# A change to a kernel

A Trainium2 kernel in raw Bass. Each change is traced through the code before it is run; then its result is given, and at the end why.

## The inputs

From the reference program:

~~~python
D_MODEL = 1024
BATCH = 1
SEQ = 256
DEPTH = 2
ATT_HEADS = 4
ATT_HEAD_DIM = 64
ATT_WIDTH = ATT_HEADS * ATT_HEAD_DIM
DILATED_PATTERNS = ((128, 1), (512, 4), (2048, 16))
POOL_WINDOWS = (2, 4, 8, 16)
POOL_GROUP_DIM = 64
POOL_WIDTH = len(POOL_WINDOWS) * POOL_GROUP_DIM
DN_HEADS = 4
DN_HEAD_DIM = 128
DN_WIDTH = DN_HEADS * DN_HEAD_DIM
DN_CONV = 4
DN_CHUNK = 64
MIX_WIDTH = ATT_WIDTH + POOL_WIDTH + DN_WIDTH
IN_SPLITS = (ATT_WIDTH, ATT_WIDTH, ATT_WIDTH, POOL_WIDTH,
             DN_WIDTH, DN_WIDTH, DN_WIDTH, DN_WIDTH, DN_HEADS, DN_HEADS)
IN_WIDTH = sum(IN_SPLITS)
D_FF = 2816
ROPE_THETA = 10000.0
EPS = 1e-6
kernel_name = "hybrid_dilated_pool_deltanet_macaron"
_drawn_inputs = setup_inputs
def setup_inputs(seed: int = 0) -> dict:
    key = jax.random.key(seed)
    ks = jax.random.split(key, 24)
    nrm = lambda kk, shape, fan_in: jax.random.normal(kk, shape, jnp.float32) * (fan_in ** -0.5)
    gain = lambda kk, shape: 1.0 + 0.05 * jax.random.normal(kk, shape, jnp.float32)
    L = DEPTH
    x = jax.random.normal(ks[0], (BATCH, SEQ, D_MODEL), jnp.float32)
    positions = jnp.broadcast_to(jnp.arange(SEQ, dtype=jnp.int32), (BATCH, SEQ))
    dt = jnp.exp(jax.random.uniform(ks[12], (L, DN_HEADS), jnp.float32,
                                    math.log(1e-3), math.log(1e-1)))
    dt_bias = dt + jnp.log(-jnp.expm1(-dt))
    a_log = jnp.log(jax.random.uniform(ks[11], (L, DN_HEADS), jnp.float32, 1.0, 16.0))
    return {
        "x": x,
        "positions": positions,
        "ffn1_norm": gain(ks[1], (L, D_MODEL)),
        "ffn1_w_gate": nrm(ks[2], (L, D_MODEL, D_FF), D_MODEL),
        "ffn1_w_up": nrm(ks[3], (L, D_MODEL, D_FF), D_MODEL),
        "ffn1_w_down": nrm(ks[4], (L, D_FF, D_MODEL), D_FF),
        "mix_norm": gain(ks[5], (L, D_MODEL)),
        "w_in": nrm(ks[6], (L, D_MODEL, IN_WIDTH), D_MODEL),
        "pool_w": nrm(ks[7], (L, len(POOL_WINDOWS), POOL_GROUP_DIM, POOL_GROUP_DIM), POOL_GROUP_DIM),
        "pool_scale": gain(ks[8], (L, POOL_WIDTH)),
        "dn_conv_w": nrm(ks[9], (L, DN_CONV, 3 * DN_WIDTH), DN_CONV),
        "dn_a_log": a_log,
        "dn_dt_bias": dt_bias,
        "dn_out_norm": gain(ks[13], (L, DN_HEAD_DIM)),
        "w_out": nrm(ks[14], (L, MIX_WIDTH, D_MODEL), MIX_WIDTH),
        "ffn2_norm": gain(ks[15], (L, D_MODEL)),
        "ffn2_w_gate": nrm(ks[16], (L, D_MODEL, D_FF), D_MODEL),
        "ffn2_w_up": nrm(ks[17], (L, D_MODEL, D_FF), D_MODEL),
        "ffn2_w_down": nrm(ks[18], (L, D_FF, D_MODEL), D_FF),
        "final_norm": gain(ks[19], (D_MODEL,)),
    }
def setup_inputs(seed=0):
    import zlib
    import numpy as np
    out = dict(_drawn_inputs(seed))
    spreads = {}
    factors = {}
    for name, (base, spread) in spreads.items():
        noise = np.random.default_rng([zlib.crc32(name.encode()), seed]).standard_normal(out[name].shape)
        drawn = base * np.exp(spread * noise) if base else spread * noise
        out[name] = jnp.asarray(drawn.astype(out[name].dtype))
    for name, factor in factors.items():
        out[name] = (out[name] * factor).astype(out[name].dtype)
    return out
~~~

## The kernel

This version passes the check below. Parts that the changes do not touch are left out, as marked.

~~~python
import math
from contextlib import ExitStack
import numpy as np
import concourse.bass as bass
from concourse import mybir
F32 = mybir.dt.float32
F32R = mybir.dt.float32r
I32 = mybir.dt.int32
ALU = mybir.AluOpType
ACT = mybir.ActivationFunctionType
AX = mybir.AxisListType
P = 128
D_MODEL = 1024
SEQ = 256
# ... lines 15 to 17 left out
HALVES = SEQ // P
KT = D_MODEL // P
# ... lines 20 to 25 left out
    layer, n = layer + n // 3, n % 3
# ... lines 27 to 34 left out
DN_HEADS = 4
DN_SCALE = 128 ** -0.5
TAPS = 4
UNITS = HALVES * DN_HEADS
ROPE_THETA = 10000.0
COL_AQ, COL_DQ, COL_DK, COL_DV, COL_DZ, IN_WIDTH = 0, 1024, 1536, 2048, 2560, 3080
GATES = 2 * DN_HEADS
SLOTS = 6
OUT_PIECES = KT
OUT_ORDER = (2, 3, 0, 1, 4, 5, 6, 7)
POS_GATES, POS_QK, POS_V, POS_Z, POS_LATE, FIRST_OUT = 6, 7, 15, 19, 23, 25
ATT_EARLY = 6
ATT_BANKS = (0, 1, 2, 0, 1, 2, 2, 3)
MIX_SLOTS = [0, 1, 3, 4, 2, 5] * 3 + [0, 1, 3, 4, 2, 0, 1] + [5, 3, 4, 2, 0, 1, 5, 2]
MIX_PIECES = len(MIX_SLOTS)
assert MIX_PIECES == FIRST_OUT + OUT_PIECES
FFN_PIECES = 3 * TILES
LAYER_PIECES = 2 * FFN_PIECES + MIX_PIECES
MIX_BASE = FFN_PIECES
# ... lines 54 to 60 left out
def mix_occupant(i):
    for q in range(i - 1, -1, -1):
        if MIX_SLOTS[q] == MIX_SLOTS[i]:
            return q
# ... lines 65 to 75 stand in the diff
C_FIRST = C_ONES + P
# ... lines 77 to 83 stand in the diff
C_END = C_GATE + 2 * DN_HEADS
R_CONV = 0
# ... lines 86 to 88 left out
def constants():
    c = np.zeros((P, C_END), np.float32)
    r, k = np.arange(P)[:, None], np.arange(P)[None, :]
# ... lines 92 to 99 stand in the diff
        c[:, C_LEVEL + n * EVEN:C_LEVEL + (n + 1) * EVEN] = full.reshape(P, -1, 2, s)[:, :, 0, :].reshape(P, EVEN)
    c[:, C_GATE:C_GATE + GATES] = r % GATES == np.arange(GATES)[None, :]
    c[:, C_ONES:C_ONES + P] = 1.0
    for n, away in enumerate((0, P, 0)):
        d = away + r - k
        count = np.zeros_like(d)
# ... lines 106 to 111 left out
        at = C_POOL + g * (SEQ + P)
# ... lines 113 to 119 left out
    def __init__(self, sem, per_layer, start=0):
        self.sem, self.per_layer, self.start = sem, per_layer, start
    def at(self, layer, n):
        return self.sem, layer * self.per_layer + n + self.start
def build(nc, x, positions, ffn1_norm, ffn1_w_gate, ffn1_w_up, ffn1_w_down, mix_norm, w_in, pool_w,
# ... lines 125 to 127 left out
    with ctx:
        def sb(name, shape, dt=F32):
            return ctx.enter_context(nc.sbuf_tensor(name, shape, dt))
        def signal(name, per_layer=0, start=0):
            return Signal(ctx.enter_context(nc.semaphore(name)), per_layer, start)
        cst = sb("cst", [P, C_END])
        xr = sb("xr", [P, HALVES, D_MODEL])
        X = sb("X", [P, KT, 2, SEQ], F32R)
        Xh, Xl = X[:, :, 0, :], X[:, :, 1, :]
        raw = sb("raw", [P, SLOTS, D_MODEL])
        Wh = sb("Wh", [P, SLOTS, D_MODEL], F32R)
        Wl = sb("Wl", [P, SLOTS, D_MODEL], F32R)
# ... lines 140 to 171 left out
        dec = sb("dec", [P, UNITS, P])
        grow = sb("grow", [P, UNITS, P])
        arena_at = nc.sbuf_base
        arena = sb("arena", [P, 4 * UNITS * P])
        four = nc.alloc_sbuf_tensor_at("four", [P, 4, UNITS, P], F32, offset=arena_at)
        X0 = nc.alloc_sbuf_tensor_at("X0", [P, KT, 2, SEQ], F32R, offset=arena_at)
# ... lines 178 to 185 stand in the diff
        kT = sb("kT", [P, 2, SEQ])
        pr = sb("pr", [P, 2, 3 * P])
# ... lines 188 to 207 left out
        bank = [ctx.enter_context(nc.psum_tensor(f"bank{i}", [P, NW], F32)) for i in range(8)]
# ... lines 209 to 237 left out
        hi_cast = signal("hi_cast", LAYER_PIECES)
# ... lines 239 to 256 left out
        xs_hi = signal("xs_hi", 4)
        xs_lo = signal("xs_lo", 4)
# ... lines 259 to 277 left out
        proj = signal("proj", 16)
# ... lines 279 to 288 left out
        gates_proj = signal("gates_proj", 1)
# ... lines 290 to 300 left out
        diff_done = signal("diff_done", 2)
# ... lines 302 to 304 left out
        lt_seen = signal("lt_seen", 2)
        at_done = signal("at_done", 4)
# ... lines 307 to 314 stand in the diff
        pm_done = signal("pm_done", 2 * N_LEVELS)
        dd_done = signal("dd_done", 2 * N_LEVELS)
        dt_done = signal("dt_done", 2 * len(LEVELS))
        dt_edge = signal("dt_edge", 4)
# ... lines 319 to 345 left out
        att_in = signal("att_in", 8)
# ... lines 347 to 369 left out
        def cols(ap, layer, first, width=P):
            return ap[layer, :, bass.ds(first, width)].rearrange("(k p) c -> p k c", p=P)
        def piece(t, s):
            return t[:, s, :].rearrange("p (k c) -> p k c", k=KT)
        block = ctx.enter_context(nc.Block())
        @block.sync
        def _(sp):
            for c in range(HALVES):
                sp.dma_start(xr[:, c, :], x[0, c * P:(c + 1) * P, :]).then_inc(x_in[c].sem, 16)
            def load(layer, index, s, src, dst):
                sp.wait_ge(*lo_cast.at(layer, index - SLOTS + 1))
                sp.dma_start(dst, src).then_inc(landed[s].sem, 16)
# ... lines 382 to 388 left out
            def load_ffn(layer, f):
                if f == 1:
                    gate, up, down = FFN[f]
                    for s in (3, 4, 0, 1, 5, 2):
                        t, j = divmod(s, 3)
                        last = max(i for i in range(MIX_PIECES) if MIX_SLOTS[i] == s)
                        sp.wait_ge(*lo_cast.at(layer, MIX_BASE + last + 1))
                        src = (cols(gate, layer, t * P), cols(up, layer, t * P), down[layer, t * P:(t + 1) * P, :])[j]
                        sp.dma_start(raw[:, s, :] if j == 2 else piece(raw, s), src).then_inc(landed[s].sem, 16)
# ... lines 398 to 405 left out
            for layer in range(DEPTH):
                load_ffn(layer, 0)
                for i in range(MIX_PIECES):
                    s, q = MIX_SLOTS[i], mix_occupant(i)
                    sp.wait_ge(*lo_cast.at(layer, MIX_BASE + q + 1 if q >= 0
                                           else FFN_BASE[0] + FFN_PIECES - SLOTS + s + 1))
                    if i < FIRST_OUT:
                        h, j = divmod(i - POS_QK, 2)
                        first = (COL_AQ + i * P if i < POS_GATES else IN_WIDTH - GATES if i == POS_GATES
# ... lines 415 to 417 left out
                        src = cols(w_in, layer, first, width)
                        dst = raw[:, s, 0:KT * width].rearrange("p (k c) -> p k c", k=KT)
                    else:
                        k = OUT_ORDER[i - FIRST_OUT]
                        src, dst = w_out[layer, k * P:(k + 1) * P, :], raw[:, s, :]
                    sp.dma_start(dst, src).then_inc(landed[s].sem, 16)
# ... lines 424 to 433 left out
        def _(pool):
# ... lines 435 to 497 left out
            pool.dma_start(cst[:, C_FIRST:], consts[:, C_FIRST:]).then_inc(masks_in.sem, 16)
            for layer in range(DEPTH):
                ffn(layer, 0)
                for p in range(KT // 2):
                    b = slice(2 * p, 2 * p + 2)
                    pool.wait_ge(*xs_hi.at(layer, p + 1))
                    nc.gpsimd.tensor_tensor(Xl[:, b, :], xs[:, b, :], Xh[:, b, :].bitcast(F32),
                                            ALU.subtract).then_inc(xs_lo.sem, 1)
# ... lines 506 to 513 stand in the diff
                                        ALU.mult).then_inc(tri_g.sem, 1)
                for c in range(HALVES):
                    pool.wait_ge(*lt_raw.at(layer, 2 * c + 2))
                    pool.sem_inc(lt_seen.sem, 1)
                    u = LT[:, 4 * c:4 * c + 4, :]
                    nc.gpsimd.affine_select(out=u, in_=u, compare_op=ALU.not_equal, fill=one, base=0,
# ... lines 520 to 540 left out
        def _(pe):
            for s, n in ((gates_done, 2), (ups_done, 2), (downs_done, 2)):
                pe.sem_inc(s.sem, n)
            def turn_norms():
                pe.wait_ge(norms_in.sem, 16 * 3)
                norms = 3 * DEPTH * KT
                nc.tensor.transpose(bank[7][:, 0:norms], nrm_rows, cst[0:norms, C_IDENT:C_IDENT + norms]).then_inc(
                    norms_turned.sem, 1)
            def turn_params():
                pe.wait_ge(rows_in.sem, 16 * 3)
                for l in range(DEPTH):
                    nc.tensor.transpose(bank[2][:, l * P:l * P + R_END], prm_rows[:, l, :],
                                        cst[0:R_END, C_IDENT:C_IDENT + R_END]).then_inc(prm_turned.sem, 1)
            def three(outp, lh, ll, rh, rl, start, stop):
                nc.tensor.matmul(outp, lh, rh, start=start, stop=False)
                nc.tensor.matmul(outp, lh, rl, start=False, stop=False)
                return nc.tensor.matmul(outp, ll, rh, start=False, stop=stop)
            def column_piece(outp, s, ready=None):
                for k in range(KT):
                    if ready is not None and k % 2 == 0:
                        ready(k // 2)
                    m = three(outp, piece(Wh, s)[:, k, :], piece(Wl, s)[:, k, :], Xh[:, k, :], Xl[:, k, :],
                              k == 0, k == KT - 1)
                return m
            def wide_piece(b, s, layer, index):
                pe.wait_ge(*hi_cast.at(layer, index + 1))
# ... lines 567 to 590 left out
            def first_pair(layer, f, between):
                n, T, base = 2 * f, f * TILES, FFN_BASE[f]
                def half(b, s, i, wait=False):
                    if i == 0:
                        pe.wait_ge(*hi_cast.at(layer, base + s + 1))
# ... lines 596 to 631 left out
            def att_part(layer, j, ks, ready=None):
# ... lines 633 to 635 left out
                s0, s1, t = MIX_SLOTS[pos], MIX_SLOTS[pos + 1], slice(c * P, (c + 1) * P)
                xh, xl = (X0h, X0l) if early else (Xh, Xl)
                pair = slice(s0, s1 + 1, s1 - s0)
# ... lines 639 to 646 left out
            def enter_mixer(layer):
                def ready(i):
                    block_ready(layer, 1, i)
                def split(pos):
                    pe.wait_ge(*lo_cast.at(layer, MIX_BASE + pos + 1))
# ... lines 652 to 738 left out
            def mixer(layer):
                def split(i):
                    pe.wait_ge(*lo_cast.at(layer, MIX_BASE + i + 1))
                pe.wait_ge(masks_in.sem, 16)
                enter_mixer(layer)
                for i in range(8):
                    split(POS_QK + i)
                    if i == 0:
                        pe.wait_ge(*att_read.at(layer, ATT_EARLY))
                    if i == 1:
                        pe.wait_ge(*gates_copied.at(layer, 1))
                    column_piece(bank[i][:, 0:SEQ], MIX_SLOTS[POS_QK + i],
                                 (lambda p: pe.wait_ge(*xs_lo.at(layer, p + 1))) if i == 0 else None).then_inc(proj.sem, 1)
                for h in range(2):
                    split(POS_V + h)
                    pe.wait_ge(*convd.at(layer, 2 + h))
                    column_piece(bank[1 + h][:, 0:SEQ], MIX_SLOTS[POS_V + h]).then_inc(proj.sem, 1)
# ... lines 756 to 770 left out
                for h in (2, 3):
# ... lines 772 to 778 left out
                    column_piece(bank[(5 + h) % 8][:, 0:SEQ], MIX_SLOTS[POS_V + h]).then_inc(proj.sem, 1)
                def z_piece(h):
                    split(POS_Z + h)
                    pe.wait_ge(*ln2.at(layer, 2 + h))
                    column_piece(bank[4 + h][:, 0:SEQ], MIX_SLOTS[POS_Z + h]).then_inc(proj.sem, 1)
# ... lines 784 to 795 left out
                for n in range(4):
# ... lines 797 to 806 left out
                    for j in range(2):
                        c, h = divmod(2 * n + j, DN_HEADS)
                        t = slice(c * P, (c + 1) * P)
# ... lines 810 to 819 stand in the diff
                    for h in range(DN_HEADS):
                        m = nc.tensor.transpose(bank[6 + c][:, h * P:(h + 1) * P], VT[:, h, c * P:(c + 1) * P], ident)
# ... lines 822 to 826 left out
                def turn_qk():
                    pe.wait_ge(*roped.at(layer, 4))
                    for j in range(2):
                        for c in range(HALVES):
                            for pair in range(2):
# ... lines 832 to 856 stand in the diff
                    if n == 0:
                        pe.wait_ge(*d0_done.at(layer, c + 1))
                        pe.wait_ge(*z_act.at(layer, c + 1))
# ... lines 860 to 867 stand in the diff
                def level_d(n, c):
                    pe.wait_ge(*pm_done.at(layer, 2 * n + c + 1))
                    if n == 0:
                        pe.wait_ge(*v_copied.at(layer, c + 1))
# ... lines 872 to 879 stand in the diff
                    pe.wait_ge(*d_done.at(layer, 6 + c + 1))
# ... lines 881 to 935 stand in the diff
                    b = bank[h % 2]
                    if h >= 2:
# ... lines 938 to 977 left out
                def out_quarter(pos, c, n):
                    s, k = MIX_SLOTS[FIRST_OUT + pos], OUT_ORDER[pos]
                    return three(acc[c][n][:, :], Xh[:, k, c * P:(c + 1) * P], Xl[:, k, c * P:(c + 1) * P],
                                 Wh[:, s, n * NW:(n + 1) * NW], Wl[:, s, n * NW:(n + 1) * NW],
                                 pos == 0, pos == KT - 1)
                def out_product(pos):
                    out_ready_for(pos)
                    for c in range(HALVES):
                        for n in range(2):
# ... lines 987 to 992 stand in the diff
                m.then_inc(vn_ps.sem, 1)
# ... lines 994 to 996 left out
                for j in range(2):
                    for a in range(2):
                        g = 2 * j + a
                        at = C_POOL + g * (SEQ + P)
                        u = slice(768 + g * POOL_DIM, 768 + (g + 1) * POOL_DIM)
                        ob = bank[2 + j][a * POOL_DIM:(a + 1) * POOL_DIM, :]
                        nc.tensor.matmul(ob[:, 0:SEQ], big[:, 0, u], cst[:, at:at + SEQ], start=True, stop=False,
                                         skip_group_check=True)
                        m = nc.tensor.matmul(ob[:, P:SEQ], big[:, 1, u], cst[:, at + SEQ:at + SEQ + P],
# ... lines 1006 to 1011 stand in the diff
                m.then_inc(st_ps.sem, 1)
# ... lines 1013 to 1089 left out
        def _(act):
            def hi(s):
                return nc.scalar.activation(Wh[:, s, :], raw[:, s, :], ACT.Copy).then_inc(hi_cast.sem, 1)
            def hi_mix(layer, i):
                s = MIX_SLOTS[i]
                act.wait_ge(landed[s].sem, layer * landed[s].per_layer
                            + 16 * (SLOT_USES_FFN + MIX_SLOTS[:i].count(s) + 1))
                sig, n = mix_free(i)
                act.wait_ge(*sig.at(layer, n))
                if i == POS_GATES:
                    nc.scalar.activation(gate_weights[:, :, 0, :], gate_raw, ACT.Copy).then_inc(hi_cast.sem, 1)
                else:
                    hi(s)
# ... lines 1103 to 1136 left out
            def enter(layer, n):
                first = layer == 0 and n == 0
# ... lines 1139 to 1142 left out
                def split(j):
                    k = SPLIT_ORDER[j]
                    if j % 4 >= 2:
                        act.wait_ge(*xl_done.at(layer, 8 * n + j - 1))
                    nc.scalar.activation((X0h if n == 1 else Xh)[:, k, :], xt(n, k), ACT.Copy,
                                         scale=nrm_all[:, n, layer, k:k + 1]).then_inc(xh_done.sem, 1)
# ... lines 1149 to 1186 left out
            def up_low(layer, f, t, par):
# ... lines 1188 to 1190 left out
                nc.scalar.activation(low[:, 1, par, :], ubank[par][:, SEQ:], ACT.Copy).then_inc(ulow_done.sem, 1)
            def hidden_high(layer, f, t, par):
# ... lines 1193 to 1195 left out
                nc.scalar.activation(aH[:, par, :], hid[:, par, :], ACT.Copy).then_inc(ah_done.sem, 1)
# ... lines 1197 to 1217 left out
            def last_step(layer, f, follow):
# ... lines 1219 to 1226 left out
                nc.scalar.activation(aH[:, 1, 0:P], hid[:, 1, 0:P], ACT.Copy).then_inc(half_ah.sem, 1)
                act.wait_ge(*mul_done.at(layer, (f + 1) * TILES))
                nc.scalar.activation(aH[:, 1, P:], hid[:, 1, P:], ACT.Copy).then_inc(ah_done.sem, 1)
# ... lines 1230 to 1239 left out
            def mixer(layer):
# ... lines 1241 to 1243 left out
                def conv_first(i):
                    col = R_CONV + 3 * 3 * DN_HEADS + tap_row(i)
                    act.wait_ge(*proj.at(layer, i + 1))
# ... lines 1247 to 1264 left out
                def z_silu(h):
                    act.wait_ge(*proj.at(layer, 13 + h))
                    nc.scalar.activation(SZ[:, h, :], bank[(4, 5, 2, 3)[h]][:, 0:SEQ],
                                         ACT.Silu).then_inc(z_act.sem, 1)
                def copy_half(j):
                    g, c = divmod(j, 2)
                    at = slice(2 * g * P, (2 * g + 2) * P)
                    act.wait_ge(*att_in.at(layer, j + 1))
                    src = bank[ATT_BANKS[j]][:, 0:2 * P]
                    if j < ATT_EARLY:
                        act.wait_ge(*rcol_done.at(layer, c + 1))
                        act.wait_ge(*ss_done.at(layer, 8))
                        op = nc.scalar.activation(big[:, c, at], src, ACT.Copy, scale=stat[:, c, 7:8])
                    else:
                        op = nc.scalar.activation(big[:, c, at], src, ACT.Copy)
                    op.then_inc(att_read.sem, 1)
                def scaled_high(p):
                    b = slice(2 * p, 2 * p + 2)
                    act.wait_ge(*xs_raw.at(layer, 2 * p + 2))
                    nc.scalar.activation(Xh[:, b, :], xs[:, b, :], ACT.Copy).then_inc(xs_hi.sem, 1)
# ... lines 1285 to 1288 left out
                copy_half(2)
                hi_mix(layer, 6)
                scaled_high(0)
                scaled_high(1)
                hi_mix(layer, 7)
# ... lines 1294 to 1302 stand in the diff
                act.wait_ge(*prm_set.at(layer, 1))
                for i in range(8):
                    hi_mix(layer, i + 12)
# ... lines 1306 to 1335 left out
                for c in range(HALVES):
                    act.wait_ge(*diff_done.at(layer, c + 1))
# ... lines 1338 to 1340 left out
                z_silu(0)
                z_silu(1)
                for i in range(8, 12):
                    conv_silu(i)
# ... lines 1345 to 1351 stand in the diff
                    nc.scalar.activation(V[:, 4 * c:4 * c + 4, :].rearrange("p u d -> p (u d)"), bank[6 + c][:, :],
                                         ACT.Copy).then_inc(v_copied.sem, 1)
                act.wait_ge(*k_turned.at(layer, 1))
                nc.scalar.activation(Kn.rearrange("p u d -> p (u d)"), bank[0][:, :], ACT.Copy).then_inc(k_copied.sem, 1)
                for n, s in enumerate(LEVELS):
# ... lines 1357 to 1383 stand in the diff
                    nc.scalar.activation(DT[0:HALF, 4 * c:4 * c + 4, HALF:],
                                         bank[6 + c][0:HALF, 0:4 * HALF].rearrange("p (u s) -> p u s", u=4),
                                         ACT.Copy).then_inc(dt_edge.sem, 1)
                copy_half(7)
                for j in range(2):
                    act.wait_ge(*qk_turned.at(layer, j + 1))
                    nc.scalar.activation((qT, kT)[j][:, :, :].rearrange("p a t -> p (a t)"), bank[j][:, :],
                                         ACT.Copy).then_inc(qk_copied.sem, 1)
# ... lines 1392 to 1411 left out
                def copy_weights(h):
                    act.wait_ge(*pr_turned.at(layer, h + 1))
                    nc.scalar.activation(prT[:, h % 2, :], bank[7][:, 0:3 * P], ACT.Copy).then_inc(pr_copied.sem, 1)
                act.wait_ge(*st_ps.at(layer, 1))
                nc.scalar.activation(St.rearrange("p u d -> p (u d)"), bank[7][:, :], ACT.Copy).then_inc(st_done.sem, 1)
# ... lines 1417 to 1419 left out
                nc.scalar.activation(O[:, 0:4, :].rearrange("p u d -> p (u d)"), bank[4][:, :],
                                     ACT.Copy).then_inc(o_done.sem, 1)
                for j in range(2):
                    act.wait_ge(*pool_ps.at(layer, j + 1))
                    nc.scalar.activation(pooled[:, j, :], bank[2 + j][:, 0:SEQ], ACT.Copy).then_inc(pool_copied.sem, 1)
# ... lines 1425 to 1437 left out
                nc.scalar.activation(Xh[:, 0, :], bank[4][:, 0:SEQ], ACT.Copy).then_inc(att_hi.sem, 1)
# ... lines 1439 to 1441 left out
                nc.scalar.activation(Xh[:, 1, :], bank[5][:, 0:SEQ], ACT.Copy).then_inc(att_hi.sem, 1)
                for c in range(HALVES):
                    act.wait_ge(*y_gated.at(layer, c + 1))
                    nc.scalar.activation(Xh[:, 4:8, c * P:(c + 1) * P], Yf[:, 4 * c:4 * c + 4, :],
                                         ACT.Copy).then_inc(y_hi.sem, 1)
                hi_mix(layer, 31)
                hi_mix(layer, 32)
            act.dma_start(cst[:, 0:C_FIRST], consts[:, 0:C_FIRST]).then_inc(consts_in.sem, 16)
# ... lines 1450 to 1479 left out
        def _(dve):
# ... lines 1481 to 1483 left out
            def lo_piece(layer, index, s):
                dve.wait_ge(*hi_cast.at(layer, index + 1))
                lo(s)
            def lo_mix(layer, i):
                lo_piece(layer, MIX_BASE + i, MIX_SLOTS[i])
            def lo_gates(layer):
                dve.wait_ge(*hi_cast.at(layer, MIX_BASE + POS_GATES + 1))
# ... lines 1491 to 1504 left out
            def enter(layer, n, update_quarter=None):
                def split(j):
                    k = SPLIT_ORDER[j]
                    dve.wait_ge(*xh_done.at(layer, 8 * n + j + 1))
                    h, l = (X0h, X0l) if n == 1 else (Xh, Xl)
                    nc.vector.scalar_tensor_tensor(l[:, k, :], xt(n, k), nrm_all[:, n, layer, k:k + 1],
                                                   h[:, k, :].bitcast(F32), ALU.mult, ALU.subtract).then_inc(xl_done.sem, 1)
# ... lines 1512 to 1593 left out
            def step(layer, f, t, par):
                s = 3 * (1 - par)
                def cast(j):
                    dve.wait_ge(*hi_cast.at(layer, t * 3 + (FFN_BASE[f] + 3 + j + 1)))
# ... lines 1598 to 1659 left out
            def mixer(layer):
                def conv_rest(i):
                    src = ([bank[b] for b in range(8)] + [bank[1], bank[2], bank[7], bank[0]])[i]
# ... lines 1663 to 1688 left out
                lo_mix(layer, 4)
                lo_mix(layer, 5)
                take_root(layer, 1)
                dve.wait_ge(*rb_done.at(layer, 2))
# ... lines 1693 to 1704 stand in the diff
                lo_mix(layer, 20)
                conv_rest(8)
                lo_mix(layer, 21)
# ... lines 1708 to 1744 left out
                for c in range(HALVES):
# ... lines 1746 to 1750 left out
                    op.then_inc(diff_done.sem, 1)
                dve.wait_ge(*eg_done.at(layer, 1))
                nc.vector.tensor_scalar(neg_e[:, 0:8], eg[:, 0:8], -1.0, None, ALU.mult).then_inc(neg_eg.sem, 1)
                def unit_gram(n):
# ... lines 1755 to 1758 left out
                    for j in range(2):
                        u = 2 * n + j
                        op = nc.vector.scalar_tensor_tensor(LT[:, u, :], b[:, j, 1, :], beta[:, u:u + 1], dec[:, u, :],
                                                            ALU.mult, ALU.mult)
                    op.then_inc(lt_raw.sem, 1)
                    nc.vector.tensor_tensor(aT[:, 2 * n:2 * n + 2, :], b[:, :, 0, :], dec[:, 2 * n:2 * n + 2, :],
                                            ALU.mult).then_inc(at_done.sem, 1)
# ... lines 1766 to 1783 stand in the diff
                        if n:
                            turn_blocks(n, c)
                        dve.wait_ge(*p_done.at(layer, 2 * n + c + 1))
                        nc.vector.tensor_tensor(PM[:, 4 * c:4 * c + 4, 0:EVEN],
                                                bank[4 + c][:, 0:4 * EVEN].rearrange("p (u t) -> p u t", u=4), mask,
                                                ALU.mult).then_inc(pm_done.sem, 1)
                    lo_mix(layer, POS_LATE + n)
# ... lines 1791 to 1809 stand in the diff
                    u = slice(4 * c, 4 * c + 4)
                    dve.wait_ge(*vn_ps.at(layer, c + 1))
                    nc.vector.tensor_tensor(Vn[:, u, :], bank[(4, 7)[c]][:, :].rearrange("p (u d) -> p u d", u=4),
                                            beta[:, u].unsqueeze(2).broadcast_to([P, 4, P]), ALU.mult).then_inc(vn_done.sem, 1)
# ... lines 1814 to 1864 left out
                nc.vector.tensor_tensor(QS, bank[6][:, :].rearrange("p (u d) -> p u d", u=4),
                                        eg[:, 4:8].unsqueeze(2).broadcast_to([P, 4, P]), ALU.mult).then_inc(qs_done.sem, 1)
# ... lines 1867 to 1874 left out
                for j in range(2):
                    dve.wait_ge(*pool_hi.at(layer, j + 1))
                    nc.vector.scalar_tensor_tensor(Xl[:, 2 + j, :], bank[2 + j][:, 0:SEQ],
                                                   prm[:, R_PSCALE + j:R_PSCALE + j + 1],
                                                   Xh[:, 2 + j, :].bitcast(F32), ALU.mult, ALU.subtract).then_inc(pool_lo.sem, 1)
# ... lines 1880 to 1899 left out
                for c in range(HALVES):
                    dve.wait_ge(*y_hi.at(layer, c + 1))
                    nc.vector.tensor_tensor(Xl[:, 4:8, c * P:(c + 1) * P], Yf[:, 4 * c:4 * c + 4, :],
                                            Xh[:, 4:8, c * P:(c + 1) * P].bitcast(F32), ALU.subtract).then_inc(y_lo.sem, 1)
# ... lines 1904 to 1968 left out
~~~

## The check

Each version is built for the chip and then run in the instruction-level simulator with its race detector on. The run must end, and the outputs must be finite and agree with the reference within bounds. A version can fail by a data race, a semaphore race, a deadlock, NaN or inf, wrong values, a read of memory that it has not written, or a refusal by the build. The simulator fills memory that was never written with NaN and refuses most reads of bytes that still belong to an earlier tile.

## Change 1, to the kernel above

~~~diff
--- before.py
+++ after.py
@@ -65,11 +65,13 @@
     return -1
 LN_EXP, SILU = "natural_log_exp_and_others", "silu_and_others"
 LEVELS = (2, 4, 8, 16)
+Z_LEVELS = 2
 N_LEVELS = len(LEVELS) + 2
-BLOCK = 32
-QUARTERS = [slice(BLOCK * i, BLOCK * (i + 1)) for i in range(P // BLOCK)]
-EVEN = BLOCK // 2
 HALF = P // 2
+BLOCKS = [slice(0, HALF), slice(HALF, P)]
+QUARTER = P // 4
+QUARTERS = [slice(QUARTER * i, QUARTER * (i + 1)) for i in range(4)]
+EVEN = HALF // 2
 C_IDENT = 0
 C_FREQ = C_IDENT + P
 C_ONES = C_FREQ + ATT_DIM // 2
@@ -77,7 +79,7 @@
 C_TRI = C_FIRST
 C_NEG = C_TRI + P
 C_PAIR = C_NEG + P
-C_LEVEL = C_PAIR + BLOCK
+C_LEVEL = C_PAIR + HALF
 C_ATT = C_LEVEL + EVEN * len(LEVELS)
 C_POOL = C_ATT + 3 * P
 C_GATE = C_POOL + len(POOL_WINDOWS) * (SEQ + P)
@@ -92,8 +94,8 @@
     c[:, C_IDENT:C_IDENT + P] = r == k
     c[:, C_TRI:C_TRI + P] = r <= k
     c[:, C_NEG:C_NEG + P] = np.where(r <= k, 0.0, -1e30)
-    q, e = r % BLOCK, np.arange(BLOCK)[None, :]
-    c[:, C_PAIR:C_PAIR + BLOCK] = np.where(q == e, 1.0, np.where((q % 2 == 0) & (e == q + 1), -1.0, 0.0))
+    q, e = r % HALF, np.arange(HALF)[None, :]
+    c[:, C_PAIR:C_PAIR + HALF] = np.where(q == e, 1.0, np.where((q % 2 == 0) & (e == q + 1), -1.0, 0.0))
     for n, s in enumerate(LEVELS):
         below = ((q // s) % 2 == 1) & (e // s == q // s - 1)
         full = np.where(q == e, 1.0, np.where(below, -1.0, 0.0))
@@ -178,8 +180,8 @@
         LT, aT, Dm, DT = (four[:, i, :, :] for i in range(4))
         X0h, X0l = X0[:, :, 0, :], X0[:, :, 1, :]
         PM = sb("PM", [P, UNITS, P])
-        D32 = sb("D32", [P, UNITS, BLOCK])
-        T32 = sb("T32", [P, UNITS, BLOCK])
+        D64 = sb("D64", [P, UNITS, HALF])
+        T64 = sb("T64", [P, UNITS, HALF])
         qkr = sb("qkr", [P, HALVES, 512])
         rtmp = VT[:, :, :].rearrange("p (c a) t -> p c (a t)", c=HALVES)
         qT = sb("qT", [P, 2, SEQ])
@@ -307,8 +309,7 @@
         lt_done = signal("lt_done", 2)
         dt0_done = signal("dt0_done", 1)
         cleared = signal("cleared", 1)
-        dm_joined = signal("dm_joined", 1)
-        dt_joined = signal("dt_joined", 1)
+        dt_joined = signal("dt_joined", 2)
         d0_done = signal("d0_done", 2)
         d_done = signal("d_done", 2 * N_LEVELS - 2)
         p_done = signal("p_done", 2 * N_LEVELS)
@@ -506,8 +507,7 @@
                 if layer == 0:
                     trig_tables()
                 pool.wait_ge(*gates_proj.at(layer, 1))
-                nc.gpsimd.memset(Dm[0:BLOCK, :, BLOCK:HALF], 0.0)
-                nc.gpsimd.memset(DT[:, :, :], 0.0).then_inc(cleared.sem, 1)
+                nc.gpsimd.memset(DT[:, :, 0:HALF], 0.0).then_inc(cleared.sem, 1)
                 pool.wait_ge(*gstep.at(layer, 16))
                 nc.gpsimd.tensor_tensor(grow[:, :, :], tri.unsqueeze(1).broadcast_to([P, UNITS, P]),
                                         ga[:, 9, 0:8].unsqueeze(2).broadcast_to([P, UNITS, P]),
@@ -810,10 +810,9 @@
                         m = nc.tensor.matmul(b[:, j * SEQ:(j + 1) * SEQ].rearrange("p (a t) -> p a t", a=2),
                                              QK[:, h, 1, t], QK[:, h, :, t], start=True, stop=True)
                     m.then_inc(gram.sem, 1)
-                for h in (2, 3):
-                    split(POS_Z + h)
-                    pe.wait_ge(*diff_done.at(layer, h - 1))
-                    column_piece(bank[h][:, 0:SEQ], MIX_SLOTS[POS_Z + h]).then_inc(proj.sem, 1)
+                split(POS_Z + 2)
+                pe.wait_ge(*diff_done.at(layer, 1))
+                column_piece(bank[2][:, 0:SEQ], MIX_SLOTS[POS_Z + 2]).then_inc(proj.sem, 1)
                 for c in range(HALVES):
                     pe.wait_ge(*conv_act.at(layer, 12))
                     pe.wait_ge(*at_done.at(layer, c + 1))
@@ -832,25 +831,26 @@
                                 m = nc.tensor.transpose(bank[j][:, pair * SEQ + c * P:pair * SEQ + (c + 1) * P],
                                                         qkr[:, c, j * 256 + pair * P:j * 256 + (pair + 1) * P], ident)
                         m.then_inc(qk_turned.sem, 1)
-                def late_of(j):
-                    c = j % 2
-                    s0, s1 = MIX_SLOTS[POS_LATE], MIX_SLOTS[POS_LATE + 1]
-                    return (bank[ATT_BANKS[j]][:, 0:2 * P].rearrange("p (s c) -> p s c", s=2),
-                            slice(c * P, (c + 1) * P), slice(s0, s1 + 1, s1 - s0))
-                def late_high(j, ks):
-                    out, t, pair = late_of(j)
-                    pe.wait_ge(*hi_cast.at(layer, MIX_BASE + POS_LATE + 2))
+                def z_part(ks):
+                    s = MIX_SLOTS[POS_Z + 3]
+                    split(POS_Z + 3)
+                    pe.wait_ge(*diff_done.at(layer, 2))
+                    for k in ks:
+                        m = three(bank[3][:, 0:SEQ], piece(Wh, s)[:, k, :], piece(Wl, s)[:, k, :], Xh[:, k, :], Xl[:, k, :],
+                                  k == 0, k == KT - 1)
+                    if ks[-1] == KT - 1:
+                        m.then_inc(proj.sem, 1)
+                def att_late(j, ks):
+                    s0, s1, t = MIX_SLOTS[POS_LATE], MIX_SLOTS[POS_LATE + 1], slice((j % 2) * P, (j % 2 + 1) * P)
+                    pair = slice(s0, s1 + 1, s1 - s0)
+                    out = bank[ATT_BANKS[j]][:, 0:2 * P].rearrange("p (s c) -> p s c", s=2)
+                    split(POS_LATE + 1)
                     pe.wait_ge(*z_act.at(layer, j - ATT_EARLY + 3))
                     for k in ks:
-                        w = Wh[:, pair, k * P:(k + 1) * P]
-                        nc.tensor.matmul(out, Xh[:, k, t], w, start=k == 0, stop=False)
-                        nc.tensor.matmul(out, Xl[:, k, t], w, start=False, stop=False)
-                def late_low(j, ks):
-                    out, t, pair = late_of(j)
-                    split(POS_LATE + 1)
-                    for k in ks:
-                        m = nc.tensor.matmul(out, Xh[:, k, t], Wl[:, pair, k * P:(k + 1) * P], start=False, stop=k == KT - 1)
-                    return m
+                        w = slice(k * P, (k + 1) * P)
+                        m = three(out, Xh[:, k, t], Xl[:, k, t], Wh[:, pair, w], Wl[:, pair, w], k == 0, k == KT - 1)
+                    if ks[-1] == KT - 1:
+                        m.then_inc(att_in.sem, 1)
                 def units(c):
                     return [(h, 4 * c + h) for h in range(DN_HEADS)]
                 def level_p(n, c):
@@ -860,8 +860,8 @@
                     else:
                         pe.wait_ge(*d_done.at(layer, 2 * (n - 1) + c + 1))
                     for h, u in units(c):
-                        for q in QUARTERS:
-                            even = D32[q, u, :].rearrange("p (n a s) -> p n a s", a=2, s=LEVELS[n])[:, :, 0, :]
+                        for q in BLOCKS:
+                            even = D64[q, u, :].rearrange("p (n a s) -> p n a s", a=2, s=LEVELS[n])[:, :, 0, :]
                             m = nc.tensor.matmul(bank[4 + c][q, h * EVEN:(h + 1) * EVEN], LT[q, u, q], even,
                                                  start=True, stop=True)
                     m.then_inc(p_done.sem, 1)
@@ -872,8 +872,8 @@
                     else:
                         pe.wait_ge(*dt_done.at(layer, 2 * (n - 1) + c + 1))
                     for h, u in units(c):
-                        for q in QUARTERS:
-                            m = nc.tensor.matmul(bank[6 + c][q, h * EVEN:(h + 1) * EVEN], T32[q, u, :], PM[q, u, 0:EVEN],
+                        for q in BLOCKS:
+                            m = nc.tensor.matmul(bank[6 + c][q, h * EVEN:(h + 1) * EVEN], T64[q, u, :], PM[q, u, 0:EVEN],
                                                  start=True, stop=True)
                     m.then_inc(dd_done.sem, 1)
                 def quarter_p(c):
@@ -881,55 +881,54 @@
                     for h, u in units(c):
                         for i in range(2):
                             even, odd = QUARTERS[2 * i], QUARTERS[2 * i + 1]
-                            m = nc.tensor.matmul(bank[4 + c][odd, h * BLOCK:(h + 1) * BLOCK], LT[even, u, odd], D32[even, u, :],
-                                                 start=True, stop=True)
+                            m = nc.tensor.matmul(bank[4 + c][odd, h * QUARTER:(h + 1) * QUARTER], LT[even, u, odd],
+                                                 D64[even, u, 0:QUARTER], start=True, stop=True)
                     m.then_inc(p_done.sem, 1)
                 def quarter_d(c):
                     pe.wait_ge(*pm_done.at(layer, 8 + c + 1))
                     pe.wait_ge(*dt_done.at(layer, 6 + c + 1))
                     q = QUARTERS
                     for h, u in units(c):
-                        at = slice(h * BLOCK, (h + 1) * BLOCK)
-                        nc.tensor.matmul(bank[6 + c][q[1], at], T32[q[1], u, :], PM[q[1], u, 0:BLOCK], start=True, stop=True)
-                        nc.tensor.matmul(bank[6 + c][q[0], at], PM[q[1], u, 0:BLOCK], T32[q[1], u, :], start=True, stop=True)
-                        m = nc.tensor.matmul(bank[6 + c][q[2], at], PM[q[3], u, 0:BLOCK], T32[q[3], u, :],
+                        at = slice(h * QUARTER, (h + 1) * QUARTER)
+                        nc.tensor.matmul(bank[6 + c][q[1], at], T64[q[1], u, QUARTER:], PM[q[1], u, 0:QUARTER], start=True, stop=True)
+                        nc.tensor.matmul(bank[6 + c][q[0], at], PM[q[1], u, 0:QUARTER], T64[q[1], u, QUARTER:], start=True, stop=True)
+                        m = nc.tensor.matmul(bank[6 + c][q[2], at], PM[q[3], u, 0:QUARTER], T64[q[3], u, QUARTER:],
                                              start=True, stop=True)
                     m.then_inc(dd_done.sem, 1)
                 def half_p(c):
                     pe.wait_ge(*d_done.at(layer, 8 + c + 1))
-                    pe.wait_ge(*dm_joined.at(layer, 1))
                     for h, u in units(c):
                         m = nc.tensor.matmul(bank[4 + c][HALF:, h * HALF:(h + 1) * HALF], LT[0:HALF, u, HALF:],
-                                             Dm[0:HALF, u, 0:HALF], start=True, stop=True)
+                                             D64[0:HALF, u, :], start=True, stop=True)
                     m.then_inc(p_done.sem, 1)
                 def half_d(c):
                     pe.wait_ge(*pm_done.at(layer, 10 + c + 1))
                     pe.wait_ge(*dt_edge.at(layer, c + 1))
-                    pe.wait_ge(*dt_joined.at(layer, 1))
                     for h, u in units(c):
                         m = nc.tensor.matmul(bank[6 + c][0:HALF, h * HALF:(h + 1) * HALF], PM[HALF:, u, 0:HALF],
-                                             DT[HALF:, u, HALF:], start=True, stop=True)
+                                             T64[HALF:, u, :], start=True, stop=True)
                     m.then_inc(dd_done.sem, 1)
+                def fill(first):
+                    for i in range(first, first + 3):
+                        if i < KT:
+                            z_part(range(i, i + 1))
+                        else:
+                            att_late(6 + (i - KT) // KT, range(i % KT, i % KT + 1))
                 for n in range(len(LEVELS)):
-                    j, k = ATT_EARLY + n // 2, 4 * (n % 2)
                     for c in range(HALVES):
                         level_p(n, c)
-                    late_high(j, range(k, k + 2))
+                    fill(6 * n)
                     for c in range(HALVES):
                         level_d(n, c)
-                    late_high(j, range(k + 2, k + 4))
+                    fill(6 * n + 3)
                 for c in range(HALVES):
                     quarter_p(c)
-                late_low(6, range(0, 4))
                 for c in range(HALVES):
                     quarter_d(c)
-                late_low(6, range(4, 8)).then_inc(att_in.sem, 1)
                 for c in range(HALVES):
                     half_p(c)
-                late_low(7, range(0, 4))
                 for c in range(HALVES):
                     half_d(c)
-                late_low(7, range(4, 8)).then_inc(att_in.sem, 1)
                 turn_qk()
                 def scores(h):
                     j, r = h // 2, (h % 2) * ATT_DIM
@@ -987,6 +986,7 @@
                             m = out_quarter(pos, c, n)
                     m.then_inc(out_used.sem, 1)
                 pe.wait_ge(*dt_edge.at(layer, 3))
+                pe.wait_ge(*dt_joined.at(layer, 1))
                 pe.wait_ge(*pm_done.at(layer, 2 * N_LEVELS))
                 for h in range(DN_HEADS):
                     m = nc.tensor.matmul(bank[4][:, h * P:(h + 1) * P], DT[:, h, :], V[:, h, :], start=True, stop=True)
@@ -1006,6 +1006,7 @@
                                              start=False, stop=True, skip_group_check=True)
                     m.then_inc(pool_ps.sem, 1)
                 pe.wait_ge(*dt_edge.at(layer, 4))
+                pe.wait_ge(*dt_joined.at(layer, 2))
                 pe.wait_ge(*vd_done.at(layer, 1))
                 for h in range(DN_HEADS):
                     m = nc.tensor.matmul(bank[7][:, h * P:(h + 1) * P], Kn[:, h, :], Vd[:, h, :], start=True, stop=True)
@@ -1294,9 +1295,9 @@
                 scaled_high(2)
                 scaled_high(3)
                 copy_half(3)
+                copy_half(4)
                 hi_mix(layer, 8)
                 hi_mix(layer, 9)
-                copy_half(4)
                 copy_half(5)
                 hi_mix(layer, 10)
                 hi_mix(layer, 11)
@@ -1345,7 +1346,6 @@
                 for i in (25, 26, 27):
                     hi_mix(layer, i)
                 z_silu(2)
-                z_silu(3)
                 for c in range(HALVES):
                     act.wait_ge(*v_turned.at(layer, c + 1))
                     act.wait_ge(*normed.at(layer, 4))
@@ -1357,27 +1357,23 @@
                     for c in range(HALVES):
                         act.wait_ge(*dd_done.at(layer, 2 * n + c + 1))
                         src = bank[6 + c][:, 0:4 * EVEN].rearrange("p (u n s) -> p u n s", u=4, s=s)
-                        even = D32[:, 4 * c:4 * c + 4, :].rearrange("p u (n a s) -> p u n a s", a=2, s=s)[:, :, :, 0, :]
+                        even = D64[:, 4 * c:4 * c + 4, :].rearrange("p u (n a s) -> p u n a s", a=2, s=s)[:, :, :, 0, :]
                         nc.scalar.activation(even, src, ACT.Copy).then_inc(d_done.sem, 1)
-                    if n == 0:
-                        hi_mix(layer, 28)
-                    if n == 1:
+                    if n == Z_LEVELS - 1:
+                        z_silu(3)
+                    if n == Z_LEVELS:
                         act.preload_act_table_set(LN_EXP)
-                act.wait_ge(*cleared.at(layer, 1))
-                act.wait_ge(*d_done.at(layer, 8))
-                nc.scalar.activation(Dm[QUARTERS[0], :, QUARTERS[0]], D32[QUARTERS[0], :, :], ACT.Copy)
-                nc.scalar.activation(Dm[QUARTERS[1], :, QUARTERS[1]], D32[QUARTERS[1], :, :],
-                                     ACT.Copy).then_inc(dm_joined.sem, 1)
+                hi_mix(layer, 28)
                 def edge(c):
                     return slice(4 * c, 4 * c + 4), bank[6 + c][:, 0:P].rearrange("p (u s) -> p u s", u=4)
                 for c in range(HALVES):
                     u, src = edge(c)
                     act.wait_ge(*dd_done.at(layer, 8 + c + 1))
-                    nc.scalar.activation(Dm[32:64, u, 0:32], src[32:64, :, :], ACT.Copy).then_inc(d_done.sem, 1)
+                    nc.scalar.activation(D64[32:64, u, 0:32], src[32:64, :, :], ACT.Copy).then_inc(d_done.sem, 1)
                 for c in range(HALVES):
                     u, src = edge(c)
-                    nc.scalar.activation(DT[0:32, u, 32:64], src[0:32, :, :], ACT.Copy)
-                    nc.scalar.activation(DT[64:96, u, 96:128], src[64:96, :, :], ACT.Copy).then_inc(dt_edge.sem, 1)
+                    nc.scalar.activation(T64[0:32, u, 32:64], src[0:32, :, :], ACT.Copy)
+                    nc.scalar.activation(T64[64:96, u, 32:64], src[64:96, :, :], ACT.Copy).then_inc(dt_edge.sem, 1)
                 copy_half(6)
                 for c in range(HALVES):
                     act.wait_ge(*dd_done.at(layer, 10 + c + 1))
@@ -1693,12 +1689,14 @@
                 for k in range(KT):
                     scaled(k)
                 lo_gates(layer)
-                for i in range(7, 12):
+                for i in range(7, 10):
                     lo_mix(layer, i)
                 dve.wait_ge(*gates_proj.at(layer, 1))
                 rows = rB[0:2 * GATES, :].unsqueeze(1).broadcast_to([2 * GATES, 2, SEQ])
                 nc.vector.tensor_tensor(gate_cols, bank[1][0:2 * GATES, :].rearrange("p (i t) -> p i t", i=2), rows,
                                         ALU.mult).then_inc(gates_copied.sem, 1)
+                for i in range(10, 12):
+                    lo_mix(layer, i)
                 for i in range(8):
                     lo_mix(layer, i + 12)
                     conv_rest(i)
@@ -1766,18 +1764,18 @@
                 for n in range(4):
                     unit_gram(n)
                 dve.wait_ge(*lt_done.at(layer, 2))
-                for q in QUARTERS:
-                    pair = cst[q, C_PAIR:C_PAIR + BLOCK].unsqueeze(1).broadcast_to([BLOCK, UNITS, BLOCK])
-                    op = nc.vector.tensor_tensor(T32[q, :, :], LT[q, :, q], pair, ALU.mult)
+                for q in BLOCKS:
+                    pair = cst[q, C_PAIR:C_PAIR + HALF].unsqueeze(1).broadcast_to([HALF, UNITS, HALF])
+                    op = nc.vector.tensor_tensor(T64[q, :, :], LT[q, :, q], pair, ALU.mult)
                 op.then_inc(dt0_done.sem, 1)
                 def flat(x, c):
                     return x[:, 4 * c:4 * c + 4, :].rearrange("p u d -> p (u d)")
                 dve.wait_ge(*dt0_done.at(layer, 1))
                 for c in range(HALVES):
-                    nc.vector.transpose(flat(D32, c), flat(T32, c)).then_inc(d0_done.sem, 1)
+                    nc.vector.transpose(flat(D64, c), flat(T64, c)).then_inc(d0_done.sem, 1)
                 def turn_blocks(n, c):
                     dve.wait_ge(*d_done.at(layer, 2 * (n - 1) + c + 1))
-                    nc.vector.transpose(flat(T32, c), flat(D32, c)).then_inc(dt_done.sem, 1)
+                    nc.vector.transpose(flat(T64, c), flat(D64, c)).then_inc(dt_done.sem, 1)
                 for n in range(len(LEVELS)):
                     mask = cst[:, C_LEVEL + n * EVEN:C_LEVEL + (n + 1) * EVEN].unsqueeze(1).broadcast_to([P, 4, EVEN])
                     for c in range(HALVES):
@@ -1791,19 +1789,21 @@
                 for c in range(HALVES):
                     turn_blocks(len(LEVELS), c)
                     dve.wait_ge(*p_done.at(layer, 8 + c + 1))
-                    nc.vector.tensor_scalar(PM[:, 4 * c:4 * c + 4, 0:BLOCK],
-                                            bank[4 + c][:, 0:4 * BLOCK].rearrange("p (u t) -> p u t", u=4), -1.0, None,
+                    nc.vector.tensor_scalar(PM[:, 4 * c:4 * c + 4, 0:QUARTER],
+                                            bank[4 + c][:, 0:4 * QUARTER].rearrange("p (u t) -> p u t", u=4), -1.0, None,
                                             ALU.mult).then_inc(pm_done.sem, 1)
-                dve.wait_ge(*cleared.at(layer, 1))
-                dve.wait_ge(*dt_done.at(layer, 8))
-                for q in QUARTERS:
-                    op = nc.vector.tensor_copy(DT[q, :, q], T32[q, :, :])
-                op.then_inc(dt_joined.sem, 1)
                 for c in range(HALVES):
                     dve.wait_ge(*p_done.at(layer, 10 + c + 1))
                     nc.vector.tensor_scalar(PM[HALF:, 4 * c:4 * c + 4, 0:HALF],
                                             bank[4 + c][HALF:, 0:4 * HALF].rearrange("p (u t) -> p u t", u=4), -1.0, None,
                                             ALU.mult).then_inc(pm_done.sem, 1)
+                dve.wait_ge(*cleared.at(layer, 1))
+                for c in range(HALVES):
+                    u = slice(4 * c, 4 * c + 4)
+                    dve.wait_ge(*dt_edge.at(layer, c + 1))
+                    for q in BLOCKS:
+                        op = nc.vector.tensor_copy(DT[q, u, q], T64[q, u, :])
+                    op.then_inc(dt_joined.sem, 1)
                 lo_mix(layer, 27)
                 lo_mix(layer, 28)
                 def new_values(c):
~~~

### Trace

1. Hunks in order.
   - Constants: `HALF`, `BLOCKS` (64 wide), `QUARTERS` (32 wide), `EVEN` 16→32, new `Z_LEVELS = 2`.
   - `C_PAIR` grows from 32 to 64 columns and `C_LEVEL` from 4·16 to 4·32. `q = r % HALF`.
   - D32/T32 become D64/T64 [128,8,64].
   - `dm_joined` goes; `dt_joined` becomes 2 per layer.
   - Pool clears only DT columns 0:64.
   - PE: z2 stays in place, z3 becomes `z_part`, and late attention becomes `att_late` with three products per k. The level, quarter and half matmuls use the new tiles, and `fill` interleaves.
   - PE waits on `dt_joined` before the DT products into banks 4 and 7.
   - ACT: `copy_half(4)` is earlier; `z_silu(3)`, `preload` and `hi_mix(28)` are later; edges go to D64/T64.
   - DVE: the gates copy sits between lo 9 and lo 10; 64-wide masks, transposes and the late DT join follow.

2. Does `nc.vector.transpose` break a 64×64 block? The Trainium skill's VectorE page says this path turns 32×32 blocks only. T64 starts as LT times the pair mask. That mask is non-zero only at q==e or at (even q, e=q+1), so both off-diagonal 32×32 pieces are zero. The levels stop at s=16: q//16=1 pairs with e//16=0, and 3 with 2, so nothing crosses 32. Every transpose, `turn_blocks(4, c)` included, therefore sees a 32-block-diagonal D64. Blockwise turning is exact there, and the cross terms arrive only afterwards.

3. Level algebra. For n=0, s=2: LT[0:64,u,0:64] as lhsT gives L, and even is [64,32]. Output is bank 4+c, rows 0:64, columns 32h to 32h+32, 128 in all. The mask keeps the diagonal (1) and −L21·D11. Then T64 as lhsT gives D·PM, which is [D11; −D22·L21·D11] in the even columns, with other rows zero. For n=2, s=8 the view has 4 groups of 8; for n=3, s=16 it has 2 groups of 16. `full.reshape(P,-1,2,s)` from [128,64] yields 32 columns, equal to EVEN. Row tiles 0 and 64 write partitions 0:64 and 64:128, so no two row tiles share a bank × quadrant.

4. Quarter stage. i=0 gives LT[0:32,u,32:64] with D64[0:32,u,0:32]; i=1 gives LT[64:96,u,96:128] with D64[64:96,u,0:32]. Both use the local diagonal block. `T64[q[1], u, QUARTER:]` is D22ᵀ for rows 32:64, and q[3] likewise. The outputs are D21 in q1, D21ᵀ in q0 and D43ᵀ in q2. PM rows from q0/q2 hold finite level-3 leftovers and are not read here.

5. Does ACT's write of D64[32:64,u,0:32] race with DVE's last transpose, which reads it? `turn_blocks(4,c)` is dt_done count 6+c+1. `quarter_d` waits for exactly that, and ACT waits `dd_done` 8+c+1 from it. This is ordered. The T64 edges go to rows 0:32 and 64:96, while `quarter_d` reads rows 32:64 and 96:128; the same dd_done orders them after the transpose's write.

6. Half stage. D64[0:64,u,:] is [[D11,0],[D21,D22]], the zero being step 2's. `half_p` waits d_done 9, 10, and the total is 8+2=10, which is `2 * N_LEVELS - 2`. `half_d` reads T64[64:,u,:] after dt_edge c+1. Two ACT writes share one increment on the second; ACT is strict FIFO, as the skill's PSUM page states. Bank 6+c was read by the same edges before dt_edge, so its rewrite is ordered. For bank 4+c the chain pm_done → quarter_d → dd_done → d_done orders DVE's read before `half_p`.

7. Are all DT bytes written? [0:64,0:64] and [64:,64:] come from the DVE join, [64:,0:64] from the memset, and [0:64,64:] from ACT. The memset overlaps only the first join and `cleared` orders it. ACT no longer waits on `cleared`, yet its columns 64: are outside the memset. X0's PE reads under those bytes precede `half_d` on PE's queue, and ACT waits `dd_done` 10+c+1. The join waits dt_edge 1 then 2 and increments dt_joined to 1, 2. Layer 1 expects 3, 4, which matches `signal("dt_joined", 2)`. PE's waits for 1 and 2 come before the first DT products. Dm lost both writers and its printed reader together.

8. `fill` by hand.
   - fill(0): z k=0..2. fill(3): k=3..5.
   - fill(6): z k=6,7, proj becomes 16, then att 6 k=0.
   - fill(15): att 6 k=7, which increments att_in to 7, then att 7 k=0,1.
   - fill(21): att 7 k=5..7, att_in 8.

   All 24 trips are used. In fill(6), `split(POS_LATE + 1)` needs lo piece 24, which DVE does after PM of n=1. That needs only p_done of level 1, already issued before fill(6). z_act 3 comes from `z_silu(2)`, before the levels. No cycle.

9. `z_silu(3)` stands after d_done of n=1. It waits proj 16 from fill(6), before level_d(1). att 7 in bank 3 waits z_act 4, and PE reaches it in n=2. Bank 2 is guarded by z_act 3. Groups in banks 2 and 3 stay open while banks 4 to 7 receive starts; `first_mm` clears one bank only. Bank 3's first z matmul waits diff_done 2, the old condition. `preload` at n=2 follows the last Silu.

10. Piece 28 uses slot 2, whose previous occupant is 22, that is z3. Does `hi_mix(28)` stall or overwrite it? `mix_free` is left out, but proj 16 exists by level 1 and the cast now follows level 3. Loads 23 to 28 wait on low casts of 18, 19, 17, 20, 21 and 22. PE needed 22's cast before v transposes in the old order, so its hidden DVE call precedes these levels. No ring appears.

11. Early gates: `copy_half(4)` needs att_in 5, from pieces 4 and 5, which DVE cast already. It frees bank 1. DVE now waits gates_proj after lo 9. PE's printed projections begin after `enter_mixer`, and nothing printed in the gates path needs lo 10 or 11. PE i=1 waits gates_copied, which DVE supplies before lo 10. The gates' own waits are left out.

12. Operands: T64, LT and cst start at partition 0 or 64 together, so VectorE's inputs share a quadrant. Matmul pairs share row starts. SBUF growth is 2·1024 bytes plus 96·4 for cst, 2432 per partition. The total cannot be formed because allocations are left out.

13. Weighing: no fault was found in the printed lines. The remaining doubts are space, the hidden `mix_free`, and an order once implied by z3 finishing early. The riskiest new access is ACT's D64[32:64,u,0:32] write beside the transpose. It is closed by `pe.wait_ge(*dt_done.at(layer, 6 + c + 1))` in `quarter_d`. The forecast is a pass.

Verdict before the run: it passes the check (chance of passing: 84 in 100).

### Result

The version passed the check.

## Why change 1 passed

A near version failed with a data race:

~~~text
RaceCondition: Serialization hazard (Pool instruction with Q7 core 4 writing SBUF partitions 64-79 then Pool instruction with Q7 core 0 writing SBUF partitions 64-79): the earlier instruction is Pool instruction #212 and engine Pool is only synchronized with Pool instructions through #208 when the current instruction issues; two Q7 cores both reading, or both writing, the same 16 SBUF partitions at the same time can corrupt data and hang the Pool engine (seen on trn2 hardware). Make the Pool engine wait for the earlier instruction's completion before it issues the current one.
Earlier instruction:
[cut]
~~~

From that version to this one:

~~~diff
--- before.py
+++ after.py
@@ -508,6 +508,5 @@
                     trig_tables()
                 pool.wait_ge(*gates_proj.at(layer, 1))
-                nc.gpsimd.memset(DT[HALF:, :, 0:HALF], 0.0).then_inc(cleared.sem, 1)
-                pool.wait_ge(*cleared.at(layer, 1))
+                nc.gpsimd.memset(DT[:, :, 0:HALF], 0.0).then_inc(cleared.sem, 1)
                 pool.wait_ge(*gstep.at(layer, 16))
                 nc.gpsimd.tensor_tensor(grow[:, :, :], tri.unsqueeze(1).broadcast_to([P, UNITS, P]),
~~~

The most fragile place is the Pool memset. It now reads `nc.gpsimd.memset(DT[:, :, 0:HALF], 0.0)` and starts at partition 0. Only the lower-left block needs zeros; DVE later overwrites the upper-left block, after `cleared`.

The near version cleared `DT[HALF:, :, 0:HALF]`, starting at partition 64. Q7 cores are counted from the operand's start, so there core 0 writes partitions 64-79. In a start-0 instruction, core 4 writes them. The message names exactly this: core 4 in Pool instruction #212, then core 0, with Pool known complete only through #208. The later instruction is the memset, since it is the only instruction whose start the repair changes; #212 is likely the last start-0 Pool work before it, whose lines are not identified. The near version's `pool.wait_ge(*cleared.at(layer, 1))` stood after the memset, so it could order only later Pool work, such as the `grow` product, and not #212.

The deciding rule comes from the message: two cores must not both write the same 16 partitions unless Pool waits for the earlier completion. The GPSIMD page adds that consecutive Pool instructions are no barrier between cores. With start 0 and all 128 partitions, each core keeps its own 16, so for this hazard neither neighbour needs a wait. The earlier kernel's Dm and DT memsets also started at 0.

The shorter matrix path holds because every D64 transpose precedes the cross-32 writes to its own units.

The trace in hindsight. Steps 2 and 5 decided most of it, and both stand: 32×32 turning is exact until the quarter edges. No step examined the memset's start partition or its Pool neighbours, the near version's fault; step 7 checked only bytes and `cleared`.

Step 7, "Dm lost both writers": four printed lines wrote Dm by name, one memset and three ACT copies.

Step 7, "The memset overlaps only the first join": it covers all units, so it overlaps the upper-left copy of both joins; the wait on `cleared` stands before both.

Step 7, "waits for 1 and 2 come before the first DT products": only wait 1 precedes the bank 4 DT product. Wait 2 stands before the Kn by Vd product in bank 7; the second DT product is not printed.

Steps 10 and 11 rested on left-out `mix_free` and gates lines. The pass settles space, and it settles `mix_free` and z3 order in the simulator; on a chip, not run.

To carry over. When a Pool instruction's partition range is added or narrowed, compare its start partition with the Pool instructions before and after it. If the starts differ and the cores' 16-partition groups overlap, look for a completion wait on each side.
